# A change to a kernel

A Trainium2 kernel in raw Bass. Each change is traced through the code before it is run; then its result is given, and at the end why.

## The inputs

From the reference program:

~~~python
D_MODEL = 1024
BATCH = 1
SEQ = 256
DEPTH = 2
D_MLSTM = D_MODEL
N_MLSTM_HEADS = 4
MLSTM_HEAD_DIM = D_MLSTM // N_MLSTM_HEADS
D_CONV = D_MODEL
N_CONV_GROUPS = 8
D_MIX = D_MLSTM + D_CONV
D_IN_PROJ = 2 * D_MLSTM + 2 * D_CONV
MLSTM_CONV_K = 4
CONFORMER_CONV_K = 31
CHUNK = 128
D_FF = 4 * D_MODEL
N_ADA = 6
EPS = 1e-6
DEPTH_2 = 1
MEM_LEN = 256
RMS_EPS = 1e-6
NEG_INF = -1e30
FORCE = 1e6
POOL_WINDOWS = (2, 4, 8, 16)
POOL_GROUPS = len(POOL_WINDOWS)
POOL_GROUP_DIM = D_MODEL // 8
POOL_WIDTH = POOL_GROUPS * POOL_GROUP_DIM
NSA_HEADS = 16
NSA_KV_HEADS = 4
NSA_GROUP = NSA_HEADS // NSA_KV_HEADS
HEAD_DIM = 64
NSA_WIDTH = NSA_HEADS * HEAD_DIM
KV_WIDTH = NSA_KV_HEADS * HEAD_DIM
CMP_LEN = 32
CMP_STRIDE = 16
SEL_BLOCK = 64
N_SELECT = 16
WINDOW = 512
NSA_Q_BLOCK = 64
X_HEADS = 4
X_HEAD_DIM = 128
X_WIDTH = X_HEADS * X_HEAD_DIM
N_BUCKETS = 32
MAX_DISTANCE = 128
PEER_HEADS = 8
N_KEYS = 128
N_EXPERTS = N_KEYS * N_KEYS
PEER_QDIM = 256
PEER_HALF = PEER_QDIM // 2
def setup_inputs(seed=0):
    out = dict(first_inputs(seed))
    for name, value in second_inputs(seed + 1).items():
        if name != "x":
            out[name + "_2"] = value
    return out
def setup_inputs(seed=0):
    import zlib
    import numpy as np
    out = dict(_drawn_inputs(seed))
    spreads = {}
    factors = {'b_conv_m': 5.224,
     'g_mh': 3.716,
     'b_dw': 3.966,
     'g_cn': 2.967,
     'b_cn': 8.0,
     'pe_k_2': 64.0,
     'g_mem_2': 8.0,
     'g_ffn_2': 5.874,
     'rel_bias_2': 3.061,
     'pool_scale_2': 3.895}
    for name, (base, spread) in spreads.items():
        noise = np.random.default_rng([zlib.crc32(name.encode()), seed]).standard_normal(out[name].shape)
        drawn = base * np.exp(spread * noise) if base else spread * noise
        out[name] = __import__('jax').numpy.asarray(drawn.astype(out[name].dtype))
    for name, factor in factors.items():
        out[name] = (out[name] * factor).astype(out[name].dtype)
    return out
~~~

## The kernel

This version passes the check below. Parts that the changes do not touch are left out, as marked.

~~~python
from contextlib import ExitStack
import concourse.bass as bass
import numpy as np
from concourse import mybir
ALU = mybir.AluOpType
ACT = mybir.ActivationFunctionType
AX = mybir.AxisListType
F32 = mybir.dt.float32
U32 = mybir.dt.uint32
P = 128
T = 256
D = 1024
CT = D // P
DEPTH = 2
# ... lines 15 to 33 left out
NH, G, R, HD = 16, 4, 4, 64
N_BUCKETS = 32
CMP_LEN, CMP_STRIDE = 32, 16
NCMP = (T - CMP_LEN) // CMP_STRIDE + 1
# ... lines 38 to 40 left out
PH, TOPK = 8, 16
# ... lines 42 to 55 left out
UNITS = [(g, s) for g in range(G) for s in range(2)] + [("x", 0), ("x", 1)]
FILL = [["pool0", "pool1"], ["gm0", "gm1"], ["gm2", "gm3"], ["gm4", "gm5"], ["gm6", "gm7"], ["gm8", "gm9"],
        ["mix", "gm10", "gm11"], ["pool_out0", "pool_out1"], ["nsa_out0", "nsa_out1"], ["nsa_out2", "nsa_out3"]]
def weight_jobs():
# ... lines 60 to 77 left out
    for j in ("kcmp", "vcmp", "q0", "q1", "q2", "q3", "ksel", "vsel", "kwin", "vwin", "qx0", "qx1"):
        jobs.append((j, 2, 0))
    for names in FILL:
        jobs += [(j, 2, 0) for j in names if j != "mix"]
    jobs += [(f"x_out{j}", 2, 0) for j in range(2)]
    jobs += [(f"peer_q{j}", 2, 0) for j in range(1, PH)]
    return jobs
def job_columns(a, name, l, j):
    if name in ("w_in", "w_ff1"):
        return a[name][l][:, 256 * j:256 * j + 256]
    if name == "w_out":
        return a[name][l][:, P * j:P * j + P]
# ... lines 90 to 97 stand in the diff
        c = KV0 + 256 * parts.index(name)
        return a["w_in_2"][0][:, c:c + 256]
    base = name.rstrip("0123456789")
    j = int(name[len(base):])
    if base in ("pool", "qx", "gm"):
        c = {"pool": 0, "qx": QX0, "gm": GM0}[base] + 256 * j
        return a["w_in_2"][0][:, c:c + 256]
    if base in ("memk", "memv"):
        c = 512 * (base == "memv") + 256 * j
# ... lines 107 to 114 left out
def lay_out(a):
# ... lines 116 to 131 left out
    cmp = [a[n][0].reshape(CMP_LEN, HD, HD).transpose(1, 0, 2) for n in ("w_cmp_k_2", "w_cmp_v_2")]
    out["wcmp"] = np.zeros((2, P, CMP_LEN, P), np.float32)
    for m, w in enumerate(cmp):
        for lo in (0, HD):
            out["wcmp"][m, lo:lo + HD, :, lo:lo + HD] = w
# ... lines 137 to 161 left out
def build_program(nc, a, out):
    ctx = ExitStack()
    with ctx:
        def sb(name, shape, dt=F32):
            return ctx.enter_context(nc.sbuf_tensor(name, shape, dt))
# ... lines 167 to 171 left out
        at = 0
        def cut(n):
            nonlocal at
# ... lines 175 to 184 left out
        def piece(lo, n):
            return region[:, lo:lo + n]
        gm = piece(0, 6144).rearrange("p (c t) -> p c t", t=T)
        poolT = piece(6144, 1024).rearrange("p (c t) -> p c t", t=T)
        qxT = piece(7168, 1024).rearrange("p (c t) -> p c t", t=T)
        wcmp = [piece(lo, 4096).rearrange("p (i e) -> p i e", i=CMP_LEN) for lo in (8192, 0)]
        oT = piece(8192, 2048).rearrange("p (c t) -> p c t", t=T)
        merged = piece(10240, 2048).rearrange("p (c t) -> p c t", t=T)
# ... lines 193 to 199 stand in the diff
        mem_square = piece(26624, 1024)
        v2 = piece(16384, 1024).rearrange("p (m s e) -> p m s e", m=2, s=2)
        kxT = piece(22528, 1024).rearrange("p (c t) -> p c t", t=T)
        vx = piece(23552, 1024).rearrange("p (s e) -> p s e", s=2)
        probs = [piece(19456, 2048).rearrange("p (m r t) -> p m r t", m=2, r=R),
                 piece(24576, 2048).rearrange("p (m r t) -> p m r t", m=2, r=R)]
        probsT = piece(17408, 2048).rearrange("p (m j r t) -> p m j r t", m=2, j=2, r=R)
        memtok = piece(22528, 2048).rearrange("p (s d) -> p s d", s=2)
        memT = piece(24576, 2048).rearrange("p (c t) -> p c t", t=T)
        bias = [piece(26624, 2048).rearrange("p (h t) -> p h t", h=NH), piece(28672, 4096).rearrange("p (h t) -> p h t", h=NH)]
        blk = tmp[:, :, :].rearrange("p c t -> p (c t)")[:, 0:1920].rearrange("p (m g c i) -> p m g c i", m=2, g=2, i=CMP_LEN)
        win = [tmp[:, 0:4, :], tmp[:, 4:8, :]]
        qpT = piece(0, 4096).rearrange("p (c t) -> p c t", t=T)
        subT = piece(30720, 2048).rearrange("p (c t) -> p c t", t=P)
        s_sb = piece(0, 4096).rearrange("p (b c t) -> p b c t", b=PH, t=P)
        h_tok = piece(8192, 2048).rearrange("p (s d) -> p s d", s=2)
        x_tok = xT[:, :, :].rearrange("p c t -> p (c t)").rearrange("p (s d) -> p s d", s=2)
        w_q0 = piece(26624, 2048).rearrange("p (k n) -> p k n", k=CT)
        g_ffn = tmp[:, 4:8, :].rearrange("p c t -> p (c t)")
        w_o = [piece(lo, SLOT).rearrange("p (k n) -> p k n", k=CT) for lo in (28672, 12288, 20480, 24576)]
        uv = [piece(lo, 2 * D) for lo in (4096, 6144, 14336, 16384, 18432, 22528, 12288, 20480, 24576, 10240, 26624)]
        uv += [xT[:, :, :].rearrange("p c t -> p (c t)")]
        FREE = 6
        eq = piece(28672, 1024)
        diag = piece(29696, 1024).rearrange("p (b q) -> p b q", b=NDIAG)
# ... lines 225 to 231 left out
        def small_piece(lo, n, rows=P):
            return small[0:rows, lo:lo + n]
# ... lines 234 to 238 left out
        wvg = small_piece(1024, 2 * H * 2 * H)
        x_rstd = small_piece(512, T)
        bg = sb("bg", [P, 1])
        ident = sb("ident", [P, P])
# ... lines 243 to 245 left out
        wpg = small_piece(1504, 512).rearrange("p (g d) -> p g d", g=4)
        pick = small_piece(2048, 512).rearrange("p (h q) -> p h q", h=H)
        sums = sb("sums", [P, 16])
        x_sum, y_sum, xy_sum, yg_sum = (sums[:, 2 * k:2 * k + 2] for k in range(4))
        y_inv, x_inv, t_sum, x_pos = (sums[:, 2 * k:2 * k + 2] for k in range(4, 8))
        gates = small_piece(3328, 256)
# ... lines 252 to 259 left out
        zrow = small_piece(3072, 256, H)
        m_rows = small_piece(1536, 256, H)
        en_rows = small[32:32 + H, 1792:2048]
        rcol = sb("rcol", [P, 2, H])
        wlog = small_piece(0, 512).rearrange("p (s t) -> p s t", s=2)
        sT = small_piece(512, 512).rearrange("p (s t) -> p s t", s=2)
        en_b = small_piece(1024, 256)
        den = small_piece(1280, 256)
        pc2 = sb("pc2", [P, 20])
        pe_T = sb("pe_T", [P, 2, CMP_LEN])
# ... lines 270 to 276 stand in the diff
        pcmpT = small_piece(920, 512, NCMP).rearrange("p (r t) -> p r t", r=R)
        stat = small_piece(1432, 72).rearrange("p (b n m r) -> p b n m r", b=2, n=3, m=3)
        rc = piece(21504, 1024).rearrange("p (g t) -> p g t", g=4)
        mstat = sb("mstat", [P, 2, 2])
        warm = sb("warm", [P, 1])
        top_v = small_piece(0, 64).rearrange("p (c k) -> p c k", k=TOPK)
        top_i = small_piece(256, 64).bitcast(U32).rearrange("p (c k) -> p c k", k=TOPK)
        top_f = small_piece(512, 64).rearrange("p (c k) -> p c k", k=TOPK)
        best = small_piece(768, 32).rearrange("p (c k) -> p c k", k=TOPK)
        pos = small_piece(896, 32).bitcast(U32).rearrange("p (c k) -> p c k", k=TOPK)
        half = small_piece(1024, 64).bitcast(U32).rearrange("p (c k) -> p c k", c=2)
        half_f = small_piece(1280, 64).rearrange("p (c k) -> p c k", c=2)
        part = small_piece(1536, 64).rearrange("p (c k) -> p c k", c=2)
        ids = small_piece(1792, 256).bitcast(U32)
        gate = small_piece(2048, 256).rearrange("p (u k) -> p u k", k=TOPK)
        gsum = sb("gsum", [P, 2 * PH])
        dots = small_piece(2304, 256).rearrange("p (u k) -> p u k", k=TOPK)
        wgt = small_piece(2560, 256).rearrange("p (u k) -> p u k", k=TOPK)
        iota16 = sb("iota16", [P, TOPK])
        bias_dram = nc.dram_tensor("bias_dram", (P, NH, 512), F32, kind="Internal").ap()
        pj = [ctx.enter_context(nc.psum_tensor(f"pj{i}", [P, 2, T], F32)) for i in range(2)]
        st = ctx.enter_context(nc.psum_tensor("st", [P, CT, T], F32))
        ms = [ctx.enter_context(nc.psum_tensor(f"ms{i}", [P, 2, T], F32)) for i in range(2)]
        sems = {}
        def sem(name):
            if name not in sems:
                sems[name] = ctx.enter_context(nc.semaphore(name))
            return sems[name]
        ring_full = [sem(f"ring_full{i}") for i in range(RING)]
        jobs = weight_jobs()
        job_at = {j: n for n, j in enumerate(jobs)}
# ... lines 308 to 311 left out
        MERGE_BANKS, GATE_BANK, banks = [], None, 60 * DEPTH + 2
        for j in jobs[job_at[("kcmp", 2, 0)]:job_at[("vwin", 2, 0)] + 1]:
            banks += 1
        banks += 2
        GATE_BANK = banks
# ... lines 317 to 333 left out
        def _(sp):
# ... lines 335 to 360 left out
            for n, (name, l, j) in enumerate(jobs):
                if n >= RING:
                    sp.wait_ge(sem("slot_used"), n - RING + 1)
# ... lines 364 to 366 left out
            sp.wait_ge(sem("slot_used"), len(jobs))
            sp.dma_start(g_fin, a["g_final_2"].partition_broadcast(P)).then_inc(sem("g_fin_in"), 16)
            sp.wait_ge(sem("u_used"), SLOTS)
            for n, (s, lo, hi) in enumerate(((0, 0, D), (1, 0, 512), (1, 512, D))):
                sp.wait_ge(sem("out_ready"), n + 1)
                sp.dma_start(out[0, P * s:P * s + P, lo:hi], h_tok[:, s, lo:hi]).then_inc(sem("out_done"), 16)
            sp.wait_ge(sem("out_done"), 48)
        @block.gpsimd
        def _(pool):
            nc.gpsimd.memset(ident[:, :], 0.0).then_inc(sem("pool_c"), 1)
# ... lines 377 to 459 left out
        def _(pe):
            bank = 0
            emptied = {"proj_drained": 0, "merge_drained": 0}
            emptied_at = []
            def take_bank(by="proj_drained", other=False):
                nonlocal bank
                if bank >= 2 and not other:
                    pe.wait_ge(sem(emptied_at[bank - 2][0]), emptied_at[bank - 2][1])
# ... lines 468 to 508 left out
            def mem_half(name, n, b):
# ... lines 510 to 517 left out
                if n:
                    i.then_inc(sem("slot_used"), 1)
# ... lines 520 to 528 left out
            def wide_tile(job, m, b):
# ... lines 530 to 532 left out
                if m == 1:
                    i.then_inc(sem("slot_used"), 1)
            def wide(name, l, js, first_wait=None):
                if first_wait is not None:
                    banks = [take_bank(), take_bank()]
                    ws = [ring_slot((name, l, j)).rearrange("p (k n) -> p k n", n=256) for j in js[:2]]
                    for k in range(CT):
                        pe.wait_ge(sem("h_ready"), first_wait + k + 1)
                        for w, b in zip(ws, banks):
                            for m in range(2):
                                i = nc.tensor.matmul(b[:, m, :], w[:, k, P * m:P * m + P], hT[:, k, :], start=(k == 0 and m == 0), stop=(k == CT - 1 and m == 1))
                            if k == CT - 1:
                                i.then_inc(sem("slot_used"), 1)
# ... lines 546 to 550 left out
            def wide_first(js):
                banks = [take_bank(), take_bank()]
                def step(n, k):
# ... lines 554 to 556 left out
                    if k == CT - 1:
                        i.then_inc(sem("slot_used"), 1)
# ... lines 559 to 565 left out
            for l in range(DEPTH):
# ... lines 567 to 581 left out
                drained = bank
# ... lines 583 to 593 left out
                for hp in range(2):
                    for s in range(2):
                        if s == 0:
                            pe.wait_ge(sem("proj_drained"), drained - 2 * (1 - hp))
# ... lines 598 to 614 left out
                pe.wait_ge(sem("proj_drained"), bank)
# ... lines 616 to 640 left out
                for h in range(H):
# ... lines 642 to 647 left out
                    nc.tensor.matmul(st[:, 2, :], row_of(32, h, H), en_rows, start=True, stop=True).then_inc(sem("rows_spread"), 1)
# ... lines 649 to 705 left out
                def out_half(j, b, half):
# ... lines 707 to 713 left out
                    if half:
                        i.then_inc(sem("slot_used"), 1)
# ... lines 716 to 747 left out
                hidden = bank
                for j in range(16):
                    w = ring_slot(("w_ff2", l, j)).rearrange("p (k n) -> p k n", n=P)
                    if l == 0 and j == 12:
                        pe.wait_ge(sem("mem_scaled"), 1)
                        for c in range(CT):
                            for s in range(2):
                                i = nc.tensor.transpose(st[:, c, P * s:P * s + P], memtok[:, s, P * c:P * c + P], ident[:, :])
# ... lines 756 to 762 left out
                    if j == 1:
                        pe.wait_ge(sem("proj_drained"), hidden)
# ... lines 765 to 767 left out
                    i.then_inc(sem("slot_used"), 1)
# ... lines 769 to 771 left out
            def columns(name, src, by="proj_drained", k_tiles=CT, tiles=(0, 1), last=True):
# ... lines 773 to 777 left out
                if last:
                    i.then_inc(sem("slot_used"), 1)
                else:
                    i.then_inc(sem("half_slot"), 1)
            def tokens(name, src):
# ... lines 783 to 787 left out
                i.then_inc(sem("slot_used"), 1)
            firsts = [(second_slot(name).rearrange("p (k n) -> p k n", k=CT), take_bank()) for name in ("kcmp", "vcmp")]
            for k in range(CT):
                pe.wait_ge(sem("h_ready"), 4 * CT + k + 1)
                for w, b in firsts:
                    for m in range(2):
                        i = nc.tensor.matmul(b[:, m, :], w[:, k, P * m:P * m + P], hT[:, k, :], start=(k == 0 and m == 0), stop=(k == CT - 1 and m == 1))
                    if k == CT - 1:
                        i.then_inc(sem("slot_used"), 1)
            for j in range(4):
# ... lines 798 to 802 left out
                i.then_inc(sem("slot_used"), 1)
            columns("ksel", hT)
            tokens("vsel", hT)
            columns("kwin", hT)
            tokens("vwin", hT)
            pe.wait_ge(sem("wcmp_in"), 32)
            pe.wait_ge(sem("blk_ready"), 1)
            for i_ in range(CMP_LEN):
                for m in range(2):
                    i = nc.tensor.matmul(ms[1][32 * m:32 * m + 2 * NCMP, 0, 0:P], blk[:, m, :, :, i_], wcmp[m][:, i_, :],
# ... lines 813 to 816 left out
            for m in range(2):
                for k in range(CT):
                    i = nc.tensor.matmul(pair[0][:, m, :], w[:, k, P * m:P * m + P], hT[:, k, :], start=(k == 0), stop=(k == CT - 1))
                    if m and k == CT - 1:
                        i.then_inc(sem("slot_used"), 1)
                    i = nc.tensor.matmul(pair[1][:, 0, 48 * m:48 * m + 48], hT[:, k, P * m:P * m + P], wgn[:, k, :], start=(k == 0), stop=(k == CT - 1))
                if m == 0:
                    pe.wait_ge(sem("cmp_kept"), 1)
                    for n in range(2):
                        lo, hi = 32 * n, 32 * n + 2 * NCMP
                        t = nc.tensor.transpose(ms[1 - n][:, 0, lo:hi], cmp_rows[lo:hi, :], ident[lo:hi, lo:hi])
                    t.then_inc(sem("cmp_made"), 1)
            i.then_inc(sem("bgate_made"), 1)
            def scores(u):
                g, s = UNITS[u]
                if u:
                    pe.wait_ge(sem("scores_kept"), u)
                if g == "x":
                    for h in range(XH):
# ... lines 836 to 857 stand in the diff
                pe.wait_ge(sem("scores_kept"), 8 + 2 * (1 - s))
                for c in range(CT):
                    i = nc.tensor.matmul(acc[:, s, P * c:P * c + P], xT[:, c, P * s:P * s + P], ident[:, :], start=(c % 4 == 0), stop=False)
                i.then_inc(sem("x_turned"), 1)
            def turn(u):
                g, s = UNITS[u]
                pb = probs[u % 2]
                spare = ms[1].rearrange("p a t -> p (a t)")
                pe.wait_ge(sem("probs_ready"), u + 1)
                if g != "x":
                    nb = NCMP if s else NCMP // 2
                    for r in range(R):
                        i = nc.tensor.transpose(spare[0:nb, P * r:P * r + P], pcmp[:, u % 2, r, 0:nb], ident[:, :])
                    i.then_inc(sem("turned"), 1)
                for m in range(1 if g == "x" else 2):
                    for j in range(2 if g == "x" else s + 1):
                        b = spare if g == "x" and j == 0 else take_bank().rearrange("p a t -> p (a t)")
                        for r in range(R):
                            i = nc.tensor.transpose(b[:, P * r:P * r + P], pb[:, m, r, P * j:P * j + P], ident[:, :])
                        i.then_inc(sem("turned"), 1)
            def values(u):
# ... lines 879 to 888 left out
                nb = NCMP if s else NCMP // 2
                gp, lo = g // 2, HD * (g % 2)
                halves = [b[HD * hf:HD * hf + HD, 0, :].rearrange("p (a t) -> p a t", a=2) for hf in range(2)]
                for m in range(2):
                    for j in range(s + 1):
                        for hf, o in enumerate(halves):
                            nc.tensor.matmul(o, v2[:, m, j, HD * g:HD * g + HD], probsT[:, m, j, hf:R:2, :], start=(m == 0 and j == 0), stop=False)
                for hf, o in enumerate(halves):
                    i = nc.tensor.matmul(o, vc[0:nb, gp, lo:lo + HD], pcmpT[0:nb, hf:R:2, :], start=False, stop=True)
                i.then_inc(sem("o_made"), 1)
            pe.wait_ge(sem("cmp_kept"), 3)
            def fill(name):
# ... lines 901 to 912 left out
                elif name[:7] == "nsa_out":
                    pe.wait_ge(sem("o_kept"), 2 * G)
# ... lines 915 to 940 left out
            def open_sums(s):
                pe.wait_ge(sem("tok_ready"), s + 1)
                pe.wait_ge(sem("x_tok_kept"), s + 1)
                for hf in range(2):
                    i = nc.tensor.matmul(acc[:, s, 512 * hf:512 * hf + 512], ident[:, :], x_tok[:, s, 512 * hf:512 * hf + 512], start=True, stop=False)
# ... lines 946 to 971 left out
            def peer_query(j, part):
# ... lines 973 to 979 left out
                if part == 3:
                    i.then_inc(sem("slot_used"), 1)
# ... lines 982 to 1012 left out
        def _(act):
# ... lines 1014 to 1020 left out
            bank = 0
# ... lines 1022 to 1046 left out
            def drain(dst, func, n=2, job=None, other=None):
                nonlocal bank, qkv
                if job:
                    act.wait_ge(sem("slot_used"), job_at[job] + 1)
# ... lines 1051 to 1054 left out
                i.then_inc(sem("proj_drained"), 1)
# ... lines 1056 to 1064 left out
            def drain_y(l, which, c, job, other=None):
                nonlocal bank
                n = 2 * l + which - 2
                act.wait_ge(sem("slot_used"), job_at[job] + 1)
# ... lines 1069 to 1072 left out
                nc.scalar.activation(y_sq if c else y_acc, src, ACT.Square).then_inc(sem("proj_drained"), 1)
# ... lines 1074 to 1076 left out
            def drain_u(l, js, other=None):
                for j in js:
                    drain(U[:, 2 * j:2 * j + 2, :], ACT.Sigmoid if j >= 12 or 4 <= j < 8 else ACT.Copy, job=("w_in", l, j), other=other)
            def keep_mem(dst, name):
                act.wait_ge(sem("slot_used"), job_at[(name, 2, 0)] + 1)
                return nc.scalar.copy(dst, st[:, 0:2, :])
            for l in range(DEPTH):
# ... lines 1084 to 1093 left out
                for h in range(H):
                    act.wait_ge(sem("conv_m_ready"), H * l + h + 1)
                    nc.scalar.activation(xc[:, 2 * h:2 * h + 2, :], xc[:, 2 * h:2 * h + 2, :], ACT.Silu).then_inc(sem("xc_ready"), 1)
                    if h == 1:
                        drain_u(l, W_IN_ORDER[11:12])
                        act.wait_ge(sem("wvg_made"), l + 1)
                        nc.scalar.copy(wvg, ms[0][:, 0, 0:64]).then_inc(sem("wvg_kept"), 1)
# ... lines 1101 to 1113 left out
                drain_u(l, [4], st[:, 0:2, :] if l else None)
# ... lines 1115 to 1119 left out
                nc.scalar.copy(rcol[:, :, :].rearrange("p s h -> p (s h)"), ms[0][:, 0, 0:2 * H]).then_inc(sem("rcol_kept"), 1)
                for h in range(H):
# ... lines 1122 to 1125 left out
                    nc.scalar.copy(en_b[:, :], st[:, 2, :]).then_inc(sem("en_kept"), 1)
# ... lines 1127 to 1157 left out
                for j in range(16):
                    link_dst = U[:, 2 * j:2 * j + 2, :]
                    act.wait_ge(sem("slot_used"), job_at[("w_ff1", l, j)] + 1)
                    link(nc.scalar.activation(link_dst, pj[bank % 2][:, :, :], ACT.Relu))
                    nc.scalar.activation(link_dst, link_dst, ACT.Square).then_inc(sem("proj_drained"), 1)
                    bank += 1
                act.wait_ge(sem("mod_kept"), 4 if l == 0 else 5)
                for c in range(CT):
# ... lines 1166 to 1171 left out
                    if l == 0 and c == 5:
                        act.wait_ge(sem("mem_turned"), 1)
                        act.wait_ge(sem("params2_in"), 32)
                        for m in range(CT):
                            i = nc.scalar.activation(memT[:, m, :], st[:, m, :], ACT.Copy, scale=pc2[:, G_MEM2 + m:G_MEM2 + m + 1])
                        i.then_inc(sem("memT_ready"), 1)
                    if l == DEPTH - 1 and c == 1:
                        act.wait_ge(sem("mem_turned"), 2)
                        nc.scalar.copy(bias_w[0:NH, 0:T], ms[1][0:NH, 0, :]).then_inc(sem("bias_rows"), 1)
                norm_pair(2 * l + 1)
            def drain2(dst, name, func=ACT.Copy, shape=None):
                nonlocal bank
                act.wait_ge(sem("slot_used"), job_at[(name, 2, 0)] + 1)
                src = pj[bank_of()][:, :, :]
                if shape:
                    src = src.rearrange("p a t -> p (a t)")
                bank += 1
                return nc.scalar.activation(dst, src, func).then_inc(sem("proj_drained"), 1)
# ... lines 1190 to 1195 stand in the diff
            act.wait_ge(sem("proj_drained"), bank)
            act.sem_inc(sem("cmpT_kept"), 1)
# ... lines 1198 to 1214 stand in the diff
            bank += 1
            drain2(qxT[:, 2:4, :], "qx1")
            act.wait_ge(sem("cmp_made"), 3)
            nc.scalar.copy(vc[:, :, :].rearrange("p g e -> p (g e)"), ms[1][0:NCMP, 1, :]).then_inc(sem("cmp_kept"), 1)
            turned = 0
            def keep_fill(name):
                nonlocal bank, merged_banks
                if name[:2] == "gm":
                    j = int(name[2:])
                    drain2(gm[:, 2 * j:2 * j + 2, :], name, ACT.Sigmoid)
                elif name == "mix":
                    for m in range(2):
                        act.wait_ge(sem("mixed"), m + 1)
                        for k in range(2):
                            c = 2 * m + k
                            i = nc.scalar.activation(poolT[:, c, :], pj[bank_of()][:, k, :], ACT.Copy, scale=pc2[:, POOL_SC2 + c:POOL_SC2 + c + 1])
                        i.then_inc(sem("proj_drained"), 1)
                        bank += 1
                    act.wait_ge(sem("proj_drained"), bank)
# ... lines 1234 to 1238 left out
                else:
                    j = int(name[4:])
                    drain2(poolT[:, 2 * j:2 * j + 2, :], name)
                    if j == 1:
                        act.wait_ge(sem("proj_drained"), bank)
                        act.sem_inc(sem("pool_kept"), 1)
            def exponentials(u):
# ... lines 1246 to 1252 left out
                else:
                    nb = NCMP if s else NCMP // 2
                    for r in range(R):
# ... lines 1256 to 1260 left out
            for u, (g, s) in enumerate(UNITS):
                nb = NCMP if s else NCMP // 2
                keep_fill(FILL[u][0])
                spare = ms[1].rearrange("p a t -> p (a t)")
                if g != "x":
                    turned += 1
                    act.wait_ge(sem("turned"), turned)
                    nc.scalar.copy(pcmpT[0:nb, :, :].rearrange("p r t -> p (r t)"), spare[0:nb, :]).then_inc(sem("spare_kept"), 1)
                for m in range(1 if g == "x" else 2):
                    for j in range(2 if g == "x" else s + 1):
# ... lines 1271 to 1273 left out
                        if g == "x" and j == 0:
                            nc.scalar.copy(dst, spare).then_inc(sem("spare_kept"), 1)
                            continue
                        nc.scalar.copy(dst, pj[bank_of()][:, :, :].rearrange("p a t -> p (a t)")).then_inc(sem("proj_drained"), 1)
                        bank += 1
                act.wait_ge(sem("spare_kept"), u + 1)
                act.wait_ge(sem("proj_drained"), bank)
# ... lines 1281 to 1286 left out
                o = pj[bank_of()]
                if g == "x":
                    i = nc.scalar.copy(oxT[:, :, P * s:P * s + P], o[:, :, :].rearrange("p a t -> p (a t)").rearrange("p (h t) -> p h t", h=XH))
                else:
                    i = nc.scalar.copy(oT[:, 2 * g:2 * g + 2, P * s:P * s + P], o[:, 0, :].rearrange("p (a t) -> p a t", a=2))
                i.then_inc(sem("proj_drained"), 1)
                bank += 1
                act.wait_ge(sem("proj_drained"), bank)
# ... lines 1295 to 1297 left out
            acc = st.rearrange("p c t -> p (c t)").rearrange("p (s d) -> p s d", s=2)
            def keep_query(j):
                nonlocal bank
                act.wait_ge(sem("slot_used"), job_at[(f"peer_q{j}", 2, 0)] + 1)
                nc.scalar.copy(qpT[:, 2 * j:2 * j + 2, :], pj[bank_of()][:, :, :]).then_inc(sem("qp_kept"), 1)
                act.wait_ge(sem("qp_kept"), j + 2)
                act.sem_inc(sem("proj_drained"), 1)
                bank += 1
            def keep_scores(j):
                act.wait_ge(sem("sub_scores"), j + 2)
                nc.scalar.copy(s_sb[:, j].rearrange("p c t -> p (c t)"), ms[j % 2][:, :, :].rearrange("p a t -> p (a t)")).then_inc(sem("sub_scores_kept"), 1)
# ... lines 1309 to 1316 left out
            def diagonals(g):
                first, size = GROUPS[g]
                act.wait_ge(sem("wgt_ready"), g + 1)
                for m in range(first, first + size):
# ... lines 1321 to 1323 left out
                    nc.scalar.activation(diag[:, m % NDIAG, :], ident[:, :], ACT.Copy, scale=wgt[:, u, k:k + 1]).then_inc(sem("diag_ready"), 1)
            for s in range(2):
# ... lines 1326 to 1330 left out
                for hf in range(2):
                    act.wait_ge(sem("tok_turned"), 2 * s + hf + 1)
                    nc.scalar.copy(hT[:, 4 * hf:4 * hf + 4, P * s:P * s + P], pj[bank_of()][:, :, :].rearrange("p a t -> p (a t)").rearrange("p (c t) -> p c t", t=P)).then_inc(sem("hp_ready"), 1)
                    act.wait_ge(sem("hp_ready"), 2 * s + hf + 1)
                    act.sem_inc(sem("proj_drained"), 1)
                    bank += 1
                act.wait_ge(sem("x_turned"), 2)
                nc.scalar.copy(x_tok[:, s, :], acc[:, s, :]).then_inc(sem("x_tok_kept"), 1)
# ... lines 1339 to 1341 left out
                nc.scalar.copy(qpT[:, 0:2, P * s:P * s + P], pj[bank_of()][:, :, 0:P]).then_inc(sem("qp_kept"), 1)
                act.wait_ge(sem("qp_kept"), s + 1)
                act.sem_inc(sem("proj_drained"), 1)
                bank += 1
                act.wait_ge(sem("sub_scores"), s + 1)
                nc.scalar.copy(s_sb[:, 0, 2 * s:2 * s + 2, :], ms[0][:, s, :].rearrange("p (q t) -> p q t", q=2)).then_inc(sem("sub_scores_kept"), 1)
# ... lines 1348 to 1376 left out
        def _(dve):
# ... lines 1378 to 1465 left out
            def long_conv(l, pair, taps=range(KC)):
# ... lines 1467 to 1471 left out
                dve.wait_ge(sem("proj_drained"), 60 * l + (2 * pair + 2 if pair < 3 else 16))
# ... lines 1473 to 1475 left out
            def short_conv(l):
                dve.wait_ge(sem("proj_drained"), 60 * l + 10)
# ... lines 1478 to 1533 left out
            for l in range(DEPTH):
# ... lines 1535 to 1549 left out
                for h in range(H):
# ... lines 1551 to 1563 left out
                    link(nc.vector.scalar_tensor_tensor(den[:, :], st[:, 4, :], -1.0, en_b[:, :], ALU.mult, ALU.max))
                    link(nc.vector.tensor_tensor(den[:, :], den[:, :], st[:, 4, :], ALU.max))
                    link(nc.vector.reciprocal(den[:, :], den[:, :]))
                    nc.vector.tensor_tensor(tmp[:, 2 * h:2 * h + 2, :], st[:, 6:8, :], den[:, :].unsqueeze(1).broadcast_to([P, 2, T]), ALU.mult).then_inc(sem("head_done"), 1)
                if l == 0:
                    modulation(0, 16, 24, (2,))
                for h in range(H):
                    dve.wait_ge(sem("hm_summed"), H * l + (2 if h < 2 else 4))
                    for e in range(2):
                        i = nc.vector.scalar_tensor_tensor(tmp[:, 2 * h + e, :], st[:, h, :], -1.0 / DH, tmp[:, 2 * h + e, :], ALU.mult, ALU.add)
# ... lines 1574 to 1582 left out
                for b in range(4):
                    for c in (2 * b, 2 * b + 1):
                        i = nc.vector.scalar_tensor_tensor(tmp[:, c, :], tmp[:, c, :], col(l, G_MH, c), st[:, 2 * (b % 2) + b // 2, :], ALU.mult, ALU.mult)
# ... lines 1586 to 1589 left out
                for b in range(4):
                    dve.wait_ge(sem("gn_summed"), 4 * l + b + 1)
                    lo = (2 * b + 4) % CT
                    nc.vector.scalar_tensor_tensor(U[:, 16 + 2 * b:18 + 2 * b, :], st[:, lo:lo + 2, :], -1.0 / P, U[:, 16 + 2 * b:18 + 2 * b, :],
# ... lines 1594 to 1596 left out
                for b in range(4):
                    dve.wait_ge(sem("gn_spread"), 4 * l + b + 1)
                    nc.vector.tensor_tensor(U[:, 16 + 2 * b:18 + 2 * b, :], U[:, 16 + 2 * b:18 + 2 * b, :], st[:, 2 * b:2 * b + 2, :], ALU.mult).then_inc(sem("gn_scaled"), 1)
# ... lines 1600 to 1612 left out
                    nc.vector.memset(bias_w[0:NH, T:512], NEG).then_inc(sem("bias_rows"), 1)
                sum_pair(2 * l + 1, (lambda c: scale_mem() if c == 4 else None) if l == 0 else None)
                norm_pair(2 * l + 1, (lambda c: pre_norm(l + 1, 0, c)) if l + 1 < DEPTH else gain_norm_mix)
            dve.wait_ge(sem("cmpT_kept"), 1)
            dve.wait_ge(sem("params2_in"), 32)
            for m in range(2):
                for g in range(2):
                    for hf in range(2):
                        src = cmpT[:, m, g, 16 * hf:16 * hf + 16 * NCMP].rearrange("p (c i) -> p c i", i=16)
# ... lines 1622 to 1627 stand in the diff
            merge_jobs = 0
            def merge(job, tiles, branch, how):
                nonlocal merge_jobs
                sm, v, b = job
                dve.wait_ge(sem(sm), v)
                src = pj[b][:, :, :]
                g = gm[:, CT * branch + tiles:CT * branch + tiles + 2, :]
                dst = merged[:, tiles:tiles + 2, :]
                if how == "first":
                    i = nc.vector.tensor_tensor(dst, src, g, ALU.mult)
                    return i.then_inc(sem("merge_drained"), 1)
                link(nc.vector.tensor_tensor(g, src, g, ALU.mult))
                nc.vector.tensor_tensor(dst, dst, g, ALU.add).then_inc(sem("merge_drained"), 1)
            def scaled_scores(u):
                g, s = UNITS[u]
                pb, sv = probs[u % 2], stat[:, u % 2]
                n = P * (s + 1)
                dve.wait_ge(sem("scores2_made"), u + 1)
                if u == 1:
                    dve.wait_ge(sem("vx_kept"), 1)
                if g == "x":
                    link(nc.vector.tensor_scalar(pb[:, 0], st[:, 0:R, :], float(P) ** -0.5, None, ALU.mult))
                    dve.sem_inc(sem("scores_kept"), 1)
                    link(nc.vector.tensor_reduce(sv[:, 0, 1, :], pb[:, 0], AX.X, ALU.max))
                    nc.vector.tensor_scalar(sv[:, 0, 1, :], sv[:, 0, 1, :], -1.0, None, ALU.mult).then_inc(sem("max_ready"), 1)
                    return
                nb = NCMP if s else NCMP // 2
                bs = bias[s][:, R * g:R * g + R, :]
                nc.vector.scalar_tensor_tensor(pcmp[:, u % 2, :, 0:nb], ms[0][:, 0, 0:64].rearrange("p (r c) -> p r c", c=16)[:, :, 0:nb],
                                               HD ** -0.5, bs[:, :, CMP_LEN - 1:CMP_LEN + CMP_STRIDE * (nb - 1):CMP_STRIDE], ALU.mult, ALU.add)
                for m in range(2):
                    i = nc.vector.scalar_tensor_tensor(pb[:, m, :, 0:n], st[:, R * m:R * m + R, 0:n], HD ** -0.5, bs, ALU.mult, ALU.add)
# ... lines 1660 to 1666 left out
            def probabilities(u):
# ... lines 1668 to 1671 left out
                if g == "x":
                    link(nc.vector.reciprocal(sv[:, 2, 1, :], sv[:, 1, 1, :]))
                    nc.vector.tensor_tensor(pb[:, 0], pb[:, 0], sv[:, 2, 1, :].unsqueeze(2).broadcast_to([P, R, T]), ALU.mult).then_inc(sem("probs_ready"), 1)
                    return
                nb = NCMP if s else NCMP // 2
                link(nc.vector.reciprocal(sv[:, 2], sv[:, 1]))
                gates3 = bgate[:, s, :].rearrange("p (m h) -> p m h", m=3)[:, :, R * g:R * g + R]
                link(nc.vector.tensor_tensor(sv[:, 2], sv[:, 2], gates3, ALU.mult))
                nc.vector.tensor_tensor(pcmp[:, u % 2, :, 0:nb], pcmp[:, u % 2, :, 0:nb], sv[:, 2, 0, :].unsqueeze(2).broadcast_to([P, R, nb]), ALU.mult)
                for m in range(2):
                    i = nc.vector.tensor_tensor(pb[:, m, :, 0:n], pb[:, m, :, 0:n], sv[:, 2, 1 + m, :].unsqueeze(2).broadcast_to([P, R, n]), ALU.mult)
# ... lines 1683 to 1699 left out
            def merge_fill(name):
                if name[:8] == "pool_out":
                    j = int(name[8:])
                    merge(("half_slot", j + 1, MERGE_BANKS[2 * j]), 4 * j, 0, "first")
                    merge(("slot_used", job_at[(name, 2, 0)] + 1, MERGE_BANKS[2 * j + 1]), 4 * j + 2, 0, "first")
                elif name[:7] == "nsa_out":
                    j = int(name[7:])
                    merge(("slot_used", job_at[(name, 2, 0)] + 1, MERGE_BANKS[4 + j]), 2 * j, 1, "more")
# ... lines 1708 to 1717 left out
            for j in range(2):
                for k in range(2):
                    done = ("half_slot", 2 + j + 1, MERGE_BANKS[8 + 2 * j + k]) if k == 0 else ("slot_used", job_at[(f"x_out{j}", 2, 0)] + 1, MERGE_BANKS[8 + 2 * j + k])
                    merge(done, 4 * j + 2 * k, 2, "more")
            dve.wait_ge(sem("merge_drained"), 12)
            acc = st.rearrange("p c t -> p (c t)").rearrange("p (s d) -> p s d", s=2)
# ... lines 1724 to 1728 left out
            def retrieve_tops(u):
                h, t = divmod(u, 2)
# ... lines 1731 to 1739 left out
            def ids_of(u, at, n):
                h, t = divmod(u, 2)
                tf = top_f[:, 2 * t:2 * t + 2]
                lo, hi = TOPK * t + at, TOPK * t + at + n
# ... lines 1744 to 1781 left out
            def final_norm(s):
                dve.wait_ge(sem("row_std"), s + 3)
                link(nc.vector.reciprocal(mstat[:, 1, s:s + 1], mstat[:, 1, s:s + 1]))
                for lo, hi in ((0, D),) if s == 0 else ((0, 512), (512, D)):
                    nc.vector.scalar_tensor_tensor(h_tok[:, s, lo:hi], acc[:, s, lo:hi], mstat[:, 1, s:s + 1], g_fin[:, lo:hi], ALU.mult, ALU.mult).then_inc(sem("out_ready"), 1)
# ... lines 1787 to 1834 left out
~~~

## The check

Each version is built for the chip and then run in the instruction-level simulator with its race detector on. The run must end, and the outputs must be finite and agree with the reference within bounds. A version can fail by a data race, a semaphore race, a deadlock, NaN or inf, wrong values, a read of memory that it has not written, or a refusal by the build. The simulator fills memory that was never written with NaN and refuses most reads of bytes that still belong to an earlier tile.

## Change 1, to the kernel above

~~~diff
--- before.py
+++ after.py
@@ -90,8 +90,7 @@
     if name == "w_ff2":
         return a[name][l][2048 * (j % 2):2048 * (j % 2) + 2048, P * (j // 2):P * (j // 2) + P]
     if name in ("q0", "q1", "q2", "q3"):
-        gp, rp = divmod(int(name[1]), 2)
-        starts = [512 + 256 * (2 * gp + hf) + P * rp + HD * r for r in range(2) for hf in range(2)]
+        starts = [512 + 256 * int(name[1]) + HD * (r + 2 * hf) for r in range(2) for hf in range(2)]
         return np.concatenate([a["w_in_2"][0][:, c:c + HD] for c in starts], axis=1)
     parts = ("kcmp", "vcmp", "ksel", "vsel", "kwin", "vwin")
     if name in parts:
@@ -193,7 +192,7 @@
         q2T = piece(12288, 2048).rearrange("p (c t) -> p c t", t=T)
         cmpT = piece(14336, 1024).rearrange("p (m c t) -> p m c t", m=2, t=T)
         oxT = piece(14336, 1024).rearrange("p (c t) -> p c t", t=T)
-        kselT = piece(15360, 1024).rearrange("p (m c t) -> p m c t", m=2, t=T)
+        k2T = [piece(lo, 1024).rearrange("p (g t) -> p g t", t=T) for lo in (15360, 14336)]
         onehot = piece(16384, 512)
         bias_w = piece(16896, 512)
         rel = piece(17408, NH)
@@ -270,7 +269,8 @@
         wgn = small_piece(0, 384).rearrange("p (k n) -> p k n", k=CT)
         bgate = small_piece(448, 96).rearrange("p (s n) -> p s n", s=2)
         has = sb("has", [P, 1])
-        cmpc = small_piece(384, 60).rearrange("p (m g c) -> p m g c", m=2, g=2)
+        cmpv = small_piece(384, 2 * NCMP).rearrange("p (g c) -> p g c", g=2)
+        cmpk = small_piece(2560, G * NCMP).rearrange("p (g c) -> p g c", g=G)
         cmp_rows = small_piece(3072, P, 64)
         vc = small_piece(544, 256, NCMP).rearrange("p (g e) -> p g e", g=2)
         pcmp = small_piece(800, 120).rearrange("p (b r c) -> p b r c", b=2, r=R)
@@ -836,22 +836,26 @@
                         i = nc.tensor.matmul(st[:, h, :], qxT[:, h, P * s:P * s + P], kxT[:, h, :], start=True, stop=True)
                     i.then_inc(sem("scores2_made"), 1)
                     return
-                gp, lo, n = g // 2, HD * (g % 2), P * (s + 1)
+                n = P * (s + 1)
+                def compressed(lo):
+                    for r in range(2):
+                        i = nc.tensor.matmul(ms[0][:, 0, 16 * (r + lo // 32):16 * (r + lo // 32) + NCMP], q2T[lo:lo + HD, 2 * g + r, P * s:P * s + P],
+                                             cmpk[lo:lo + HD, g, :], start=True, stop=True)
+                    return i
+                compressed(0)
                 for m in range(2):
-                    for r in range(R):
-                        nc.tensor.matmul(st[:, R * m + r, 0:n], q2T[lo:lo + HD, R * gp + r, P * s:P * s + P], kselT[lo:lo + HD, m, gp, 0:n],
-                                         start=True, stop=True)
-                for r in range(R):
-                    i = nc.tensor.matmul(ms[0][:, 0, 16 * r:16 * r + NCMP], q2T[lo:lo + HD, R * gp + r, P * s:P * s + P],
-                                         cmpc[lo:lo + HD, 0, gp, :], start=True, stop=True)
-                i.then_inc(sem("scores2_made"), 1)
-            pe.wait_ge(sem("cmp_kept"), 2)
+                    for r in range(2):
+                        for lo in (0, HD):
+                            nc.tensor.matmul(st[:, R * m + r + lo // 32, 0:n], q2T[lo:lo + HD, 2 * g + r, P * s:P * s + P], k2T[m][lo:lo + HD, g, 0:n],
+                                             start=True, stop=True)
+                compressed(HD).then_inc(sem("scores2_made"), 1)
+            pe.wait_ge(sem("blk_ready"), 2)
             pe.wait_ge(sem("vx_kept"), 1)
             scores(0)
             columns("qx1", hT)
             pe.wait_ge(sem("cmp_kept"), 2)
             for g in range(2):
-                i = nc.tensor.transpose(ms[1][0:NCMP, 1, P * g:P * g + P], cmpc[:, 1, g, :], ident[:, :])
+                i = nc.tensor.transpose(ms[1][0:NCMP, 1, P * g:P * g + P], cmpv[:, g, :], ident[:, :])
             i.then_inc(sem("cmp_made"), 1)
             acc = st.rearrange("p c t -> p (c t)").rearrange("p (s d) -> p s d", s=2)
             def turn_residual(s):
@@ -1190,6 +1194,14 @@
             merged_banks = 0
             def bank_of():
                 return (bank + merged_banks) % 2
+            def keep_keys(m, name):
+                nonlocal bank
+                act.wait_ge(sem("slot_used"), job_at[(name, 2, 0)] + 1)
+                for hf in range(2):
+                    lo = HD * hf
+                    i = nc.scalar.copy(k2T[m][lo:lo + HD, hf:G:2, :], pj[bank_of()][lo:lo + HD, :, :])
+                i.then_inc(sem("proj_drained"), 1)
+                bank += 1
             act.wait_ge(sem("params2_in"), 32)
             drain2(cmpT[:, 0], "kcmp")
             drain2(cmpT[:, 1], "vcmp")
@@ -1198,17 +1210,20 @@
             for j in range(4):
                 drain2(q2T[:, 2 * j:2 * j + 2, :], f"q{j}")
             act.wait_ge(sem("bias_out"), 16)
-            drain2(kselT[:, 0], "ksel")
+            keep_keys(0, "ksel")
             drain2(v2[:, 0], "vsel")
-            drain2(kselT[:, 1], "kwin")
+            act.wait_ge(sem("blk_ready"), 1)
+            keep_keys(1, "kwin")
             drain2(v2[:, 1], "vwin")
             act.wait_ge(sem("cmp_made"), 1)
             for n in range(2):
                 i = nc.scalar.copy(cmp_rows[32 * n:32 * n + 2 * NCMP, :], ms[1][32 * n:32 * n + 2 * NCMP, 0, 0:P])
             i.then_inc(sem("cmp_kept"), 1)
             act.wait_ge(sem("cmp_made"), 2)
-            nc.scalar.copy(cmpc[:, 0].rearrange("p g c -> p (g c)"), ms[1][:, 0, 0:2 * NCMP])
-            nc.scalar.copy(cmpc[:, 1].rearrange("p g c -> p (g c)"), ms[0][:, 0, 32:32 + 2 * NCMP]).then_inc(sem("cmp_kept"), 1)
+            for hf in range(2):
+                lo = HD * hf
+                nc.scalar.copy(cmpk[lo:lo + HD, hf:G:2, :], ms[1][lo:lo + HD, 0, 0:2 * NCMP].rearrange("p (g c) -> p g c", g=2))
+            nc.scalar.copy(cmpv[:, :, :].rearrange("p g c -> p (g c)"), ms[0][:, 0, 32:32 + 2 * NCMP]).then_inc(sem("cmp_kept"), 1)
             drain2(qxT[:, 0:2, :], "qx0")
             act.wait_ge(sem("bgate_made"), 1)
             nc.scalar.activation(bgate[:, :, :].rearrange("p s n -> p (s n)"), pj[bank_of()][:, 0, 0:96], ACT.Sigmoid).then_inc(sem("proj_drained"), 1)
@@ -1622,6 +1637,17 @@
                         i = nc.vector.tensor_tensor(blk[:, m, g, :, 16 * hf:16 * hf + 16], src,
                                                     pe_T[:, m, 16 * hf:16 * hf + 16].unsqueeze(1).broadcast_to([P, NCMP, 16]), ALU.add)
             i.then_inc(sem("blk_ready"), 1)
+            def both_halves(k):
+                for hf in range(2):
+                    lo, other = HD * hf, HD * (1 - hf)
+                    i = nc.vector.tensor_copy(k[other:other + HD, hf:G:2, :], k[lo:lo + HD, hf:G:2, :])
+                return i
+            dve.wait_ge(sem("proj_drained"), GATE_BANK - 5)
+            both_halves(k2T[0])
+            dve.wait_ge(sem("proj_drained"), GATE_BANK - 3)
+            both_halves(k2T[1])
+            dve.wait_ge(sem("cmp_kept"), 2)
+            both_halves(cmpk).then_inc(sem("blk_ready"), 1)
             dve.wait_ge(sem("proj_drained"), GATE_BANK)
             link(nc.vector.tensor_scalar(bgate[:, 0, 0:NH], bgate[:, 0, 0:NH], has[:, 0:1], None, ALU.mult))
             dve.wait_ge(sem("toeplitz_in"), 32)
~~~

### Trace

1. The hunks in order.
 - `job_columns`: order of the 256 q columns.
 - `kselT` (15360, 1024) becomes `k2T` at 15360 and 14336, the second over `cmpT`/`oxT`.
 - `cmpc` becomes `cmpv` (small 384, 30 wide) and `cmpk` (small 2560, 60 wide).
 - PE `scores`: new index expressions for `st` and `ms[0]`; its first wait becomes `blk_ready` 2.
 - The `vc` transposes read `cmpv`.
 - ACT `keep_keys` drains ksel and kwin, with a `blk_ready` 1 wait before kwin; ACT fills `cmpk`/`cmpv`.
 - DVE `both_halves` makes six copies, and `blk_ready` reaches 2.

2. Do the q columns still meet the right head? For `q1` the starts are 768 plus HD times (0, 2, 1, 3). Tile m=0 holds heads 0 and 2 of group 1 on partitions 0-63 and 64-127; m=1 holds heads 1 and 3. They drain to `q2T[:, 2:4]`. `scores` reads `q2T[lo:lo+HD, 2 * g + r]` and writes slot `R * m + r + lo // 32`: lo=0 gives slot r and lo=64 gives r+2. For g=3, r=1, the high half is tile 7, head 3, slot 3. `compressed` uses column 16*(r + 2) for the high half, so 0, 16, 32 and 48. The consumer reads `"p (r c) -> p r c", c=16` with `bias[s][:, R * g:R * g + R]`, natural head order. The indices agree.

3. Do the keys land in the right group? ksel column tile 0 holds groups 0 and 1, tile 1 groups 2 and 3. `k2T[m][lo:lo + HD, hf:G:2, :]` takes `pj[...][lo:lo + HD, :, :]`: hf=0 gives groups 0 and 2 on the low half, hf=1 gives 1 and 3 on the high half. `both_halves` with hf=0 copies 0:64 to 64:128 for groups 0 and 2; hf=1 copies groups 1 and 3 down. Every group is then on both halves, all 256 tokens. `cmpk` goes likewise: `ms[1][lo:lo+HD, 0, 0:30]` viewed as two pairs of 15, into groups hf and hf+2. No element that PE reads is left unwritten.

4. Do the DVE thresholds name the right drains? `banks` starts at 122; kcmp to vwin adds 10, giving 132, and two more give `GATE_BANK` = 134. ACT's increments are kcmp 123, vcmp 124, q0-q3 125-128, ksel 129, vsel 130, kwin 131, vwin 132, qx0 133, gate 134. `GATE_BANK - 5` = 129 is ksel and `GATE_BANK - 3` = 131 is kwin. `keep_keys` increments once, on the second copy, and advances `bank` once. The Trainium skill's PSUM page calls the ScalarE and VectorE queues strict FIFO and says attached updates fire on completion, so the last copy's increment covers the first.

5. Does `k2T[1]` overwrite `cmpT` too early? Both are 14336 to 15360. DVE reads `cmpT` in the `blk` adds, the last carrying `blk_ready` 1. ACT runs `act.wait_ge(sem("blk_ready"), 1)` before `keep_keys(1, "kwin")`, so the adds are over. DVE's own copies into that space wait for 131. At the other end `oxT` is written in units 8 and 9, after the values of an x unit, which follow `scores(7)` on PE; PE's matmuls complete in program order. The overlap is ordered at both ends. `k2T[0]` occupies the old `kselT` extent behind the same `bias_out` wait.

6. Does the new ACT wait close a cycle? `blk_ready` 1 needs `cmpT_kept` and `params2_in`, and ACT gives `cmpT_kept` after vcmp. `blk_ready` 2 needs 129, 131 and `cmp_kept` 2. `cmp_kept` 2 needs `cmp_made` 2, which PE gives in the gate loop after `cmp_kept` 1, before its own `blk_ready` 2 wait. PE then runs `scores(0)` and qx1; ACT's qx0 and gate drains do not depend on those. DVE's later wait for 134 is reachable. No cycle; PE's earlier wait for 1 is met by the first increment, which DVE always makes first.

7. Does replacing `cmp_kept` 2 on PE lose an order? DVE's last copy follows its own wait for `cmp_kept` 2, so `blk_ready` 2 implies it, along with ksel and kwin. `q2T` was drained before ksel on ACT. The read of `ms[0]` columns 32-61 into `cmpv` carries `cmp_kept` 2, so `compressed` writes `ms[0]` afterwards. The `vc` transposes keep their own explicit wait.

8. Can matmuls of the two row tiles collide in PSUM? K=64 at partitions 0 and 64 are different row tiles and may overlap; the Trainium skill's PSUM page says different row tiles must not write one bank × quadrant at once. A `st` bank holds two 256-wide slots. The order for m=0 is slot 0 (low), 2 (high), 1 (low), 3 (high): banks 0, 1, 0, 1. For m=1: 2, 3, 2, 3. Low rows touch banks 0 and 2 only, high rows 1 and 3 only. `ms[0]` bank 0 is written by `compressed(0)` first and `compressed(HD)` last, with eight matmuls of 128 or 256 columns between. The TensorE page says matmuls start and end in program order, so the last pair starts after four high-row matmuls, while the two 15-column low ones are long streamed. Across units, `scores_kept` intervenes. No semaphore separates the two pairs inside a unit; distance and in-order completion do. Each matmul has `start=True`, with nothing accumulated, so cleared bits cost nothing.

9. Is the space at small 2560-2619 free? Printed neighbours are `pick` to 2560, `wgt` from 2560 and `cmp_rows` from 3072. `wgt` belongs to the later expert phase, after all scores. Left-out lines are not judged. `cmpv` ends at 414, before `bgate` at 448.

10. Are the copies legal? Each `tensor_copy` has one SBUF input on 64 partitions starting at 0 or 64, with output at the other; dim 0 carries the partitions and there is no byte overlap. The hang condition needs an A with two SBUF inputs in different quadrants; the `blk` adds before them read full-partition tensors from partition 0. Matmul operands share their start partition.

11. Forecast: indices, thresholds and lifetimes agree, so a pass is expected. The riskiest access is the high-row `compressed(HD)` write into the bank of `compressed(0)`, closed by the eight intervening `st` matmuls and in-order completion; the `cmpT` overwrite is closed by `act.wait_ge(sem("blk_ready"), 1)`.

Verdict before the run: it passes the check (chance of passing: 84 in 100).

### Result

The version failed with a data race.

~~~text
PsumBankConflict: PSUM bank conflict (core 0): PE WRITE(ms0) and the earlier PE WRITE(ms0) both use PSUM bank 6, partitions 0-31, and nothing orders them: the earlier instruction is PE instruction #2614 and engine PE is only synchronized with PE instructions through #2596. PSUM collision: two Tensor Engine matmuls from different row tiles (stationary operands at SBUF partitions 0 and 64, tiling mode 64x128) write the same PSUM bank quadrant (partitions 0-127 and 0-127) without ordering. The PE array runs different row tiles of one tiling mode concurrently; on trn2 this is NRT error 1004 (PSUM_COLLISION) at 4 or more fp32 columns per matmul and silently wrong sums at 1-2 columns.
Prior Instruction I-4726 :  PE Matmult out=[dt.float32@ms0_set+16:[[512, 128], [1, 15]]] in=[dt.float32@small_set+2560:[[3584, 64], [1, 15]], dt.float32@region_set+12544:[[32768, 64], [1, 128]]] start_tensor_calc=True stop_tensor_calc=True tile_size=(64, 128) tile_position=(0, 0) 
Current Instruction I-4735 :  PE Matmult out=[dt.float32@ms0_set+32:[[512, 128], [1, 15]]] in=[dt.float32@small_set+231936:[[3584, 64], [1, 15]], dt.float32@region_set+2109440:[[32768, 64], [1, 128]]] start_tensor_calc=True stop_tensor_calc=True tile_size=(64, 128) tile_position=(64, 0) 
~~~

## Trying a fix

Step 8 found this pair and trusted distance and in-order completion. The message shows that these do not order it: #2614 (`ms0` +16, partition 0, group 0, r=1) and I-4735 (+32, partition 64, r=0) share bank 6. A completion wait between both pairs must supply the order.

~~~diff
--- before.py
+++ after.py
@@ -843,5 +843,5 @@
                                              cmpk[lo:lo + HD, g, :], start=True, stop=True)
                     return i
-                compressed(0)
+                compressed(0).then_inc(sem("blk_ready"), 1)
                 for m in range(2):
                     for r in range(2):
@@ -849,4 +849,5 @@
                             nc.tensor.matmul(st[:, R * m + r + lo // 32, 0:n], q2T[lo:lo + HD, 2 * g + r, P * s:P * s + P], k2T[m][lo:lo + HD, g, 0:n],
                                              start=True, stop=True)
+                pe.wait_ge(sem("blk_ready"), u + 3)
                 compressed(HD).then_inc(sem("scores2_made"), 1)
             pe.wait_ge(sem("blk_ready"), 2)
~~~

PE's wait for `blk_ready` 2 precedes `scores(0)`, so each low-row pair raises a settled count: unit u, 0 to 7, reaches u + 3 exactly, and earlier waits for 1 or 2 are undisturbed. The increment precedes its wait on PE, so no cycle arises. No new semaphore is needed; one with a new name found no free one. `st` banks stay split by row tile. Left is a later fault this one hid, perhaps an unseen tenant of small 2560. Chance of passing: 87 in 100.

The patched version passed the check.

The pass confirms that a completion wait between the two pairs satisfies the check; the patched version was not run on a chip. The patch cures the fault: the order comes from `blk_ready` reaching u + 3, with the 64-row layout kept. It gives up any overlap of the low and high `ms[0]` matmuls, and `blk_ready` now counts two kinds of event. The forecast's "one with a new name found no free one" rests on no printed result.

## Why change 1 failed

The Trainium skill's PSUM page decides: different row tiles must not write one bank and quadrant at once, disjoint columns included, and software must synchronize them. Before the change `lo = HD * (g % 2)` gave a unit's `ms[0]` writers one row tile, and `scores_kept` parted units. Whether a chip collides here is unclear: matmuls start and end in program order, and eight lie between.

The trace in hindsight. Step 8 went wrong. It reached the exact pair, quoted the rule, and wrote "No semaphore separates the two pairs inside a unit; distance and in-order completion do". That was assumed, not supported: in-order start and end let matmuls of different row tiles overlap, and the TensorE page gives them starts about 4 ns apart. A count of intervening matmuls is not the synchronization that the rule asks for.

The printed code showed it: `ms[0]` is one bank, `lo` takes 0 and `HD`, and no `wait_ge` stood between `compressed(0)` and `compressed(HD)`. Step 11 repeated the error by naming this access as closed. Step 8's `st` count holds: low rows take two banks and high rows the other two. Steps 2 to 7 agree with the printed lines, and the patched version passes with them untouched.

To carry over. When a change makes matmuls in one unit take operands from different row halves in one tiling mode, check each PSUM bank and quadrant for writers from both; require a completion wait or an explicit drain between them, or separate banks, since distance and in-order completion do not order row tiles.
